# A change to a kernel

A Trainium2 kernel in Tile. Each change is traced through the code before it is run; then its result is given, and at the end why.

## The inputs

From the reference program:

~~~python
D_MODEL = 1024
BATCH = 1
SEQ = 2048
DEPTH = 1
CHUNK = 64
Q_BLOCK = 128
N_MIXERS = 2
EPS = 1e-6
NEG_INF = -1e30
N_MEM = 256
MEM_HEADS = 4
MEM_HEAD_DIM = 64
MEM_WIDTH = MEM_HEADS * MEM_HEAD_DIM
POOL_WINDOWS = (2, 4, 8, 16)
POOL_GROUPS = len(POOL_WINDOWS)
POOL_GROUP_DIM = 192
POOL_WIDTH = POOL_GROUPS * POOL_GROUP_DIM
MLA_HEADS = 6
QK_NOPE = 128
QK_ROPE = 64
V_HEAD = 128
Q_LORA = 384
KV_LORA = 256
MLA_WIDTH = MLA_HEADS * V_HEAD
ROPE_THETA = 10000.0
MIX_WIDTH = POOL_WIDTH + MEM_WIDTH
POOL_IN = POOL_WIDTH + MEM_WIDTH + MIX_WIDTH
MLA_IN = Q_LORA + KV_LORA + QK_ROPE + MEM_WIDTH + MIX_WIDTH
N_POOL_LAYERS = (DEPTH + N_MIXERS - 1) // N_MIXERS
N_MLA_LAYERS = DEPTH // N_MIXERS
kernel_name = "hybrid_pool_mla_memory_trunk"
_drawn_inputs = setup_inputs
def setup_inputs(seed: int = 0) -> dict:
    key = jax.random.key(seed)
    ks = jax.random.split(key, 20)
    f32 = jnp.float32
    def nrm(k, shape, fan_in):
        return jax.random.normal(k, shape, f32) * (fan_in ** -0.5)
    def gain(k, shape):
        return 1.0 + 0.02 * jax.random.normal(k, shape, f32)
    x = jax.random.normal(ks[0], (BATCH, SEQ, D_MODEL), f32)
    mem = jax.random.normal(ks[1], (BATCH, N_MEM, D_MODEL), f32)
    start = jax.random.randint(ks[2], (BATCH, 1), 0, 4096, dtype=jnp.int32)
    positions = (start + jnp.arange(SEQ, dtype=jnp.int32)[None, :]).astype(jnp.int32)
    return {
        "x": x,
        "mem": mem,
        "positions": positions,
        "norm_g": gain(ks[3], (DEPTH, D_MODEL)),
        "mem_norm_g": gain(ks[4], (D_MODEL,)),
        "w_mem_kv": nrm(ks[5], (DEPTH, D_MODEL, 2 * MEM_WIDTH), D_MODEL),
        "w_out": nrm(ks[6], (DEPTH, MIX_WIDTH, D_MODEL), MIX_WIDTH),
        "pool_w_in": nrm(ks[7], (N_POOL_LAYERS, D_MODEL, POOL_IN), D_MODEL),
        "pool_w_group": nrm(ks[8], (N_POOL_LAYERS, POOL_GROUPS, POOL_GROUP_DIM, POOL_GROUP_DIM), POOL_GROUP_DIM),
        "pool_scale": gain(ks[9], (N_POOL_LAYERS, POOL_WIDTH)),
        "mla_w_in": nrm(ks[10], (N_MLA_LAYERS, D_MODEL, MLA_IN), D_MODEL),
        "mla_q_norm_g": gain(ks[11], (N_MLA_LAYERS, Q_LORA)),
        "mla_w_uq": nrm(ks[12], (N_MLA_LAYERS, Q_LORA, MLA_HEADS * (QK_NOPE + QK_ROPE)), Q_LORA),
        "mla_kv_norm_g": gain(ks[13], (N_MLA_LAYERS, KV_LORA)),
        "mla_w_ukv": nrm(ks[14], (N_MLA_LAYERS, KV_LORA, MLA_HEADS * (QK_NOPE + V_HEAD)), KV_LORA),
        "final_norm_g": gain(ks[15], (D_MODEL,)),
    }
def setup_inputs(seed=0):
    import zlib
    import numpy as np
    out = dict(_drawn_inputs(seed))
    spreads = {}
    factors = {'norm_g': 5.063, 'mem_norm_g': 27.433, 'pool_scale': 21.235, 'final_norm_g': 8.17}
    for name, (base, spread) in spreads.items():
        noise = np.random.default_rng([zlib.crc32(name.encode()), seed]).standard_normal(out[name].shape)
        drawn = base * np.exp(spread * noise) if base else spread * noise
        out[name] = __import__('jax').numpy.asarray(drawn.astype(out[name].dtype))
    for name, factor in factors.items():
        out[name] = (out[name] * factor).astype(out[name].dtype)
    return out
~~~

## The kernel

This version passes the check below. Lines that stand in the diff are not repeated here, as marked.

~~~python
from contextlib import ExitStack
import concourse.bass as bass
import concourse.tile as tile
from concourse import mybir
from concourse.masks import make_identity
from concourse._compat import with_exitstack
F32 = mybir.dt.float32
F32R = mybir.dt.float32r
BF16 = mybir.dt.bfloat16
AF = mybir.ActivationFunctionType
ALU = mybir.AluOpType
AX = mybir.AxisListType
P = 128
# ... lines 14 to 19 stand in the diff
NMEM = 256
GD = 192
NJ = 6
# ... lines 23 to 43 stand in the diff
    nc.tensor.matmul(ps, lhsT=alo, rhs=bhi, start=False, stop=stop)
@with_exitstack
# ... lines 46 to 59 stand in the diff
    ps_mm = pool("ps_mm", 4, space=bass.MemoryType.PSUM)
# ... lines 61 to 76 stand in the diff
    for l in range(2):
        sp.dma_start(out=wgb[64 * l:64 * l + 64], in_=w_g[l::2, 128:192, :].rearrange("g c e -> c g e"))
    for k in range(1, KT):
# ... lines 80 to 95 stand in the diff
        for a, ps in enumerate(pss):
            for l in range(2):
                nc.tensor.matmul(ps[:, l, :], lhsT=wus[k][:, 2 * a + l, :], rhs=wga[:, 2 * a + l, :], start=l == 0,
                                 stop=False)
# ... lines 100 to 184 stand in the diff
                _split(nc, khi[r, p, h, :], klo[r, p, h, :], kf[r], "act")
# ... lines 186 to 329 stand in the diff
                                     accum_out=su[:, h:h + 1])
            rc = small.tile([P, 2], F32, name="rc")
# ... lines 332 to 423 stand in the diff
                    nc.gpsimd.tensor_scalar(h, h, ro, 1.0, ALU.mult, ALU.mult)
                else:
                    nc.scalar.mul(h, h, ro)
                store = sp if end else nc.scalar
                store.dma_start(out=out[b * BT + t * P:b * BT + (t + 1) * P, c], in_=h)
        for dh in range(2):
            cols = halves[dh]
            pss = [[ps_mm.tile([P, BT], F32, name="mm")] for _ in range(QT)]
            parts = [[slice(0, BT)] for _ in range(QT)]
# ... lines 433 to 451 stand in the diff
                    added = nc.vector.tensor_tensor(out=h, in0=ps, in1=h, op=ALU.add)
                    acc, var = sso[:, 2, t:t + 1], sso[:, dh, t:t + 1]
                    sum_sq(h, acc)
                    before = sso[:, 0, t:t + 1] if dh and not i else var if i else EPS
                    nc.vector.tensor_scalar(var, acc, 1.0 / D, before, ALU.mult, ALU.add)
                if end:
# ... lines 458 to 473 stand in the diff
    from concourse.bass_utils import run_bass_kernel_spmd as run
    a = {k: np.asarray(v) for k, v in inputs.items()}
    c = np.ascontiguousarray
    x = c(a["x"][0])
    w_in = a["pool_w_in"][0]
    pw = NJ * P
    def tiles(w):
        return w.reshape(KT, P, -1, P).transpose(2, 1, 0, 3)
    ut = w_in[:, :pw].T.reshape(4, GD, KT, P)
    ua = ut[:, :P].transpose(2, 1, 0, 3)
    ub = ut[:, P:].reshape(2, 2 * 64, KT, P).transpose(2, 1, 0, 3)
    rows = np.arange(P)[:, None] + P * np.arange(NJ)[None, :]
    win = np.asarray(WINDOWS, np.float32)[rows // GD]
    cnt = np.minimum(np.arange(1, HALO + 1, dtype=np.float32)[None, None, :], win[:, :, None])
    args = {
        "x": x,
        "xT": c(x.reshape(NB, BT, KT, P).transpose(0, 3, 2, 1)),
        "mem": c(a["mem"][0]),
        "memT": c(a["mem"][0].reshape(NMEM, 2, 4, P).transpose(1, 3, 2, 0)),
        "norm_g": c(a["norm_g"][0].reshape(KT, P).T),
        "mem_norm_g": c(a["mem_norm_g"].reshape(KT, P).T),
        "w_mem": c(a["w_mem_kv"][0].reshape(4, 2, P, 2 * NMEM).transpose(0, 2, 1, 3)),
        "w_out": c(a["w_out"][0].reshape(4, 2, P, 2, BT).transpose(0, 3, 2, 1, 4)),
        "w_in": c(tiles(w_in[:, pw:])),
        "w_uT": c(np.concatenate([ua, ub], axis=2)),
        "w_g": c(a["pool_w_group"][0]),
        "p_scale": c(a["pool_scale"][0]),
        "final_g": c(a["final_norm_g"]),
        "cinv": (1.0 / cnt).astype(np.float32),
    }
    nc = bacc.Bacc("TRN2", target_bir_lowering=False, num_devices=1)
    aps = {k: nc.dram_tensor(f"in_{k}", v.shape, mybir.dt.from_np(v.dtype), kind="ExternalInput").ap()
           for k, v in args.items()}
    aps["out"] = nc.dram_tensor("out_y", (S, D), F32, kind="ExternalOutput").ap()
    with tile.TileContext(nc, schedule_with_timeline_sim=True) as tc:
        trunk(tc, **aps)
    r = run(nc, [{f"in_{k}": v for k, v in args.items()}], core_ids=[0])
    return r.results[0]["out_y"].reshape(1, S, D)
~~~

## The check

Each version is built for the chip and then run in the instruction-level simulator with its race detector on. The run must end, and the outputs must be finite and agree with the reference within bounds. A version can fail by a data race, a semaphore race, a deadlock, NaN or inf, wrong values, a read of memory that it has not written, or a refusal by the build. The simulator fills memory that was never written with NaN and refuses most reads of bytes that still belong to an earlier tile. Tile gives a tile its slot at its first write; tiles of one tag take their slots in the order in which the code first writes them, while other ready work may be reordered; a deadlock over slots is found when the kernel is built. The race detector takes semaphore waits and drains, with what follows from them, as order. Queue order serves between TensorE's matmuls and transposes, except in the row-tile case below; on another engine it does not order a compute instruction's write after an earlier compute instruction's read, whatever the distance. It also counts as data races, when nothing orders them, two engines on one PSUM bank and 32-partition quadrant, reads included; two matmuls from different row tiles of one tiling mode into one bank and quadrant; and two Pool instructions in which different Q7 cores both read or both write the same 16 partitions, the cores being counted from each operand's start partition. A wait on an engine's compute instruction covers its earlier compute instructions. Most reads of SBUF or PSUM bytes last written under another tensor's name are refused, padding included.

## Change 1, to the kernel above

~~~diff
--- before.py
+++ after.py
@@ -14,6 +14,7 @@
 D = 1024
 S = 2048
 KT = D // P
+KH = KT // 2
 BT = 512
 NB = S // BT
 QT = BT // P
@@ -23,21 +24,17 @@
 WINDOWS = (2, 4, 8, 16)
 HALO = 16
 EPS = 1e-6
-class _InOrder:
-    def __init__(self, tc):
-        self.tc = tc
-        self.free = False
-    def dma_start(self, **kw):
-        i = self.tc.nc.sync.dma_start(**kw)
-        return i if self.free else self.tc.keep_in_program_order(i)
-def _split(nc, hi, lo, src, hi_eng):
-    if hi_eng == "pool":
-        nc.gpsimd.tensor_scalar(hi, src, 1.0, 1.0, ALU.mult, ALU.mult)
-    elif hi_eng == "act":
-        nc.scalar.copy(hi, src)
-    else:
-        nc.vector.tensor_copy(hi, src)
-    return nc.vector.tensor_tensor(out=lo, in0=src, in1=hi.bitcast(F32), op=ALU.subtract)
+N = HALO + BT
+def _cast(nc, eng, hi, src):
+    if eng == "pool":
+        return nc.gpsimd.tensor_scalar(hi, src, 1.0, 1.0, ALU.mult, ALU.mult)
+    if eng == "act":
+        return nc.scalar.copy(hi, src)
+    return nc.vector.tensor_copy(hi, src)
+def _split(nc, hi, lo, src, hi_eng, lo_eng="dve"):
+    _cast(nc, hi_eng, hi, src)
+    e = nc.gpsimd if lo_eng == "pool" else nc.vector
+    return e.tensor_tensor(out=lo, in0=src, in1=hi.bitcast(F32), op=ALU.subtract)
 def _mm3(nc, ps, ahi, alo, bhi, blo, start, stop):
     nc.tensor.matmul(ps, lhsT=ahi, rhs=bhi, start=start, stop=False)
     nc.tensor.matmul(ps, lhsT=ahi, rhs=blo, start=False, stop=False)
@@ -46,14 +43,15 @@
 def trunk(ctx, tc, x, xT, mem, memT, norm_g, mem_norm_g, w_mem, w_out, w_in, w_uT, w_g, p_scale, final_g,
           cinv, out):
     nc = tc.nc
-    sp = _InOrder(tc)
+    sp = nc.sync
     pool = lambda name, bufs, **kw: ctx.enter_context(tc.tile_pool(name=name, bufs=bufs, **kw))
     const = pool("const", 1)
-    raw = pool("raw", 4)
-    whl = pool("whl", 3)
-    big = pool("big", 1)
-    hp = pool("hp", 8)
-    zp = pool("zp", 2)
+    sl = pool("sl", 1)
+    raw = pool("raw", 3)
+    st = pool("st", 3)
+    ch = pool("ch", 4)
+    zw = pool("zw", 7)
+    up = pool("up", 3)
     sgp = pool("sgp", 2)
     att = pool("att", 2)
     small = pool("small", 4)
@@ -61,16 +59,25 @@
     ps_s = pool("ps_s", 2, space=bass.MemoryType.PSUM)
     ps_t = pool("ps_t", 2, space=bass.MemoryType.PSUM)
     dram = pool("dram", 1, space=bass.MemoryType.DRAM)
+    def raw_tile(shape=(P, D)):
+        return raw.tile(list(shape), F32, name="raw")
+    def slot(p, half, shape=(P, KH, BT), dt=F32R):
+        return sl.tile(list(shape), dt, name=f"x{p}{half}")
+    def sub(eng, o, a, b):
+        return eng.tensor_tensor(out=o, in0=a, in1=b, op=ALU.subtract)
+    def add(eng, o, a, b):
+        return eng.tensor_tensor(out=o, in0=a, in1=b, op=ALU.add)
     zeros = small.tile([P, BT], BF16, name="junk", bufs=1)
     nc.gpsimd.memset(zeros, 0.0)
     idle = ps_t.tile([P, BT], F32, name="pt")
     for _ in range(7):
         nc.tensor.matmul(idle, lhsT=zeros[:, :P], rhs=zeros, start=True, stop=True)
-    spare = [big.tile([P, KT, BT], F32, name=n).rearrange("p k t -> p (k t)") for n in ("bh", "bl")]
-    wus = [spare[k // 5][:, (k % 5) * 6 * P:(k % 5 + 1) * 6 * P].rearrange("p (g d) -> p g d", g=6) for k in range(KT)]
-    wga = spare[1][:, 18 * P:24 * P].rearrange("p (g e) -> p g e", g=4)
-    psc = spare[1][:, 24 * P:30 * P]
-    wgb = zp.tile([P, BT], F32, name="rbc", bufs=1)[:, :2 * GD].rearrange("p (a e) -> p a e", a=2)
+    spare = [slot(p, h, (P, 2048), F32) for p in (3, 4) for h in "hl"]
+    wus = [spare[k // 2][:, (k % 2) * 6 * P:(k % 2 + 1) * 6 * P].rearrange("p (g d) -> p g d", g=6) for k in range(KT)]
+    wgp = slot(7, "l", (P, 2048), F32)
+    wga = wgp[:, :6 * P].rearrange("p (g e) -> p g e", g=4)
+    psc = wgp[:, 6 * P:12 * P]
+    wgb = up.tile([P, BT], F32, name="u")[:, :2 * GD].rearrange("p (a e) -> p a e", a=2)
     for g in range(0, 4, 2):
         sp.dma_start(out=wga[:, g:g + 2], in_=w_g[g:g + 2, 0:128, :].rearrange("g c e -> c g e"))
         sp.dma_start(out=wus[0][:, g:2 + 2 * g], in_=w_uT[0, :, g:2 + 2 * g])
@@ -80,16 +87,16 @@
         sp.dma_start(out=wus[k], in_=w_uT[k])
         if k == 1:
             sp.dma_start(out=psc, in_=p_scale.rearrange("(o f) -> o f", o=1).broadcast_to([P, 4 * GD]))
-    tails = [whl.tile([P, 2, 2, GD], F32R, name=n) for n in ("whi", "wlo")]
-    for t in tails:
-        nc.vector.memset(t.bitcast(F32), 0.0)
+    tl = slot(7, "h", (P, 2048))
+    tails = [tl[:, 4 * i * GD:4 * (i + 1) * GD].rearrange("p (a l e) -> p a l e", a=2, l=2) for i in range(2)]
+    nc.vector.memset(tl[:, :8 * GD].bitcast(F32), 0.0)
     for l in range(2):
         r = slice(64 * l, 64 * l + 64)
         _split(nc, tails[0][r, :, l, :], tails[1][r, :, l, :], wgb[r], "dve")
     w_z = dram.tile([NJ, P, KT, P], F32, name="w_z")
     for k in range(KT):
         zs = wus[k].rearrange("p g d -> p (g d)")
-        ut = att.tile([P, 2, 2, P], F32R, name=("qh", "ql", "pth", "ptl")[k % 4], bufs=1)
+        ut = ch.tile([P, 2, 2, P], F32R, name=("wh", "wl")[k % 2])
         nc.scalar.copy(ut[:, 0], wus[k][:, 4:6, :])
         nc.gpsimd.tensor_tensor(out=ut[:, 1], in0=wus[k][:, 4:6, :], in1=ut[:, 0].bitcast(F32), op=ALU.subtract)
         pss = [ps_mm.tile([P, 2, GD], F32, name="mm") for _ in range(2)]
@@ -100,85 +107,71 @@
             _mm3(nc, ps, ut[:, 0, a, :], ut[:, 1, a, :], tails[0][:, a], tails[1][:, a], False, True)
         for a, ps in enumerate(pss):
             c = slice(2 * a * GD, 2 * (a + 1) * GD)
-            if k < 6:
-                nc.vector.tensor_tensor(out=zs[:, c], in0=ps.rearrange("p l e -> p (l e)"), in1=psc[:, c], op=ALU.mult)
-            else:
-                nc.scalar.copy(zs[:, c], ps.rearrange("p l e -> p (l e)"))
-                nc.gpsimd.tensor_tensor(out=zs[:, c], in0=zs[:, c], in1=psc[:, c], op=ALU.mult)
+            nc.vector.tensor_tensor(out=zs[:, c], in0=ps.rearrange("p l e -> p (l e)"), in1=psc[:, c], op=ALU.mult)
     ident = const.tile([P, P], F32, name="ident")
     make_identity(nc, ident)
     gx = const.tile([P, KT], F32, name="gx")
     nc.scalar.dma_start(out=gx, in_=norm_g)
+    gm = const.tile([P, KT], F32, name="gm")
+    nc.scalar.dma_start(out=gm, in_=mem_norm_g)
     half = const.tile([P, QT], F32, name="half")
     nc.vector.memset(half, -0.5)
     halo = const.tile([P, NJ, HALO], F32, name="halo")
     nc.vector.memset(halo, 0.0)
+    ci = const.tile([P, NJ, HALO], F32, name="ci")
     def rstd_of(ssq, n):
         v = small.tile([P, QT], F32, name="var")
         nc.vector.tensor_scalar(v[:, :n], ssq, 1.0 / D, EPS, ALU.mult, ALU.add)
         r = small.tile([P, QT], F32, name="rstd")
         nc.gpsimd.tensor_tensor(out=r[:, :n], in0=v[:, :n], in1=half[:, :n], op=ALU.pow)
         return r
-    def sum_sq(src, acc):
-        n = src.shape[-1]
-        junk = (small.tile([P, BT], BF16, name="junk", bufs=1)[:, :n] if n <= BT else
-                att.tile([P, D], BF16, name="qh", bufs=1))
-        nc.scalar.activation(out=junk, in_=src, func=AF.Square, accum_out=acc)
+    def rows_sq(src, acc):
+        t = raw_tile()
+        sp.dma_start(out=t, in_=src)
+        nc.scalar.activation(out=t, in_=t, func=AF.Square, accum_out=acc)
     def bcast_cols(r, n, dst):
         ps = ps_mm.tile([P, BT], F32, name="mm")
         for t in range(n):
-            rb = small.tile([P, P], F32, name="rb", bufs=4)
+            rb = small.tile([P, P], F32, name="rb", bufs=2)
             nc.vector.tensor_copy(rb, r[:, t:t + 1].broadcast_to([P, P]))
             nc.tensor.matmul(ps[:, t * P:(t + 1) * P], lhsT=rb, rhs=ident, start=True, stop=True)
         nc.vector.tensor_copy(dst, ps[:, :n * P])
     khi = const.tile([P, 2, 2, NMEM], F32R, name="khi")
     klo = const.tile([P, 2, 2, NMEM], F32R, name="klo")
     vhl = const.tile([P, 2, 2, 2, P], F32R, name="vhl")
-    def load_memory(store_w_z):
-        gm = const.tile([P, KT], F32, name="gm")
-        sp.dma_start(out=gm, in_=mem_norm_g)
-        mts = [raw.tile([P, 4, NMEM], F32, name="raw") for _ in range(2)]
-        for c, mt in enumerate(mts):
+    def memory():
+        mh, ml = (slot(5, h, (P, KT, NMEM)) for h in "hl")
+        ssm = small.tile([P, 2], F32, name="ssm", bufs=1)
+        for c in range(2):
+            mt = raw_tile((P, 4, NMEM))
             sp.dma_start(out=mt, in_=memT[c])
-        ws = [load_w(w_mem[c], [P, 2, BT]) for c in range(2)]
-        store_w_z(range(5))
-        ssm = small.tile([P, 2], F32, name="ssm", bufs=1)
-        for t in range(2):
-            mt = att.tile([P, D], F32, name=("pth", "ptl")[t], bufs=1)
-            sp.dma_start(out=mt, in_=mem[t * P:(t + 1) * P, :])
-            sum_sq(mt, ssm[:, t:t + 1])
-        ws += [load_w(w_mem[c], [P, 2, BT]) for c in (2, 3)]
-        store_w_z(range(5, KT))
-        return gm, mts, ws, ssm
-    def memory(gm, mts, ws, ssm, run_ahead):
-        mhl = big.tile([P, 4, 4, NMEM], F32R, name="bh")
-        for c in range(2):
-            mt = mts[c]
-            mh, ml = mhl[:, c], mhl[:, 2 + c]
             for kk in range(4):
-                g = gm[:, 4 * c + kk:4 * c + kk + 1]
-                nc.scalar.mul(mh[:, kk, :], mt[:, kk, :], g)
-                nc.vector.scalar_tensor_tensor(out=ml[:, kk, :], in0=mt[:, kk, :], scalar=g,
-                                               in1=mh[:, kk, :].bitcast(F32), op0=ALU.mult, op1=ALU.subtract)
+                k = 4 * c + kk
+                g = gm[:, k:k + 1]
+                nc.scalar.mul(mh[:, k, :], mt[:, kk, :], g)
+                nc.vector.scalar_tensor_tensor(out=ml[:, k, :], in0=mt[:, kk, :], scalar=g,
+                                               in1=mh[:, k, :].bitcast(F32), op0=ALU.mult, op1=ALU.subtract)
         pk = [pl.tile([P, NMEM], F32, name=n) for pl, n in ((ps_s, "sc"), (ps_t, "pt")) for _ in range(2)]
         for c in range(4):
-            hi, lo = ws[c]
+            wr = raw_tile((P, 2, BT))
+            sp.dma_start(out=wr, in_=w_mem[c])
             for kk in range(2):
                 k = 2 * c + kk
-                mh, ml = mhl[:, k // 4, k % 4, :], mhl[:, 2 + k // 4, k % 4, :]
+                hi, lo = chunk(wr[:, kk, :], "pool")
                 for p in range(2):
                     w = slice(p * P, (p + 1) * P)
-                    _mm3(nc, pk[p], hi[:, kk, w], lo[:, kk, w], mh, ml, k == 0, k == KT - 1)
+                    _mm3(nc, pk[p], hi[:, w], lo[:, w], mh[:, k, :], ml[:, k, :], k == 0, k == KT - 1)
                 for t in range(2):
                     w = slice(t * P, (t + 1) * P)
-                    _mm3(nc, pk[2 + t], mh[:, w], ml[:, w], hi[:, kk, NMEM:], lo[:, kk, NMEM:], k == 0, k == KT - 1)
-        run_ahead()
+                    _mm3(nc, pk[2 + t], mh[:, k, w], ml[:, k, w], hi[:, NMEM:], lo[:, NMEM:], k == 0, k == KT - 1)
+        for t in range(2):
+            rows_sq(mem[t * P:(t + 1) * P, :], ssm[:, t:t + 1])
         rm = rstd_of(ssm, 2)
-        rmb = att.tile([P, NMEM], F32, name="pr", bufs=3)
+        rmb = up.tile([P, NMEM], F32, name="u")
         bcast_cols(rm, 2, rmb)
         nc.vector.tensor_scalar_mul(rmb, rmb, 0.125)
         for p in range(2):
-            kf = att.tile([P, NMEM], F32, name="pr", bufs=3)
+            kf = att.tile([P, NMEM], F32, name="pr")
             nc.vector.tensor_tensor(out=kf, in0=pk[p], in1=rmb, op=ALU.mult)
             for h in range(2):
                 r, o = slice(64 * h, 64 * h + 64), slice(64 - 64 * h, 128 - 64 * h)
@@ -186,144 +179,191 @@
                 nc.scalar.dma_start(out=khi[o, p, h, :].bitcast(F32), in_=khi[r, p, h, :].bitcast(F32))
                 nc.scalar.dma_start(out=klo[o, p, h, :].bitcast(F32), in_=klo[r, p, h, :].bitcast(F32))
         for t in range(2):
-            vf = att.tile([P, NMEM], F32, name="pr", bufs=3)
+            vf = att.tile([P, NMEM], F32, name="pr")
             nc.vector.tensor_scalar_mul(vf, pk[2 + t], rm[:, t:t + 1])
             src = vf.rearrange("p (a h d) -> p a h d", a=2, h=2)
             for h in range(2):
                 hi, lo = slice(64 * h, 64 * h + 64), slice(64 - 64 * h, 128 - 64 * h)
                 _split(nc, vhl[:, t, :, h, hi], vhl[:, t, :, h, lo], src[:, :, h, :], "act")
-    ci = const.tile([P, NJ, HALO], F32, name="ci")
-    gf = const.tile([P, D], F32, name="gf")
-    def load_w(src, shape):
-        wr = raw.tile(shape, F32, name="raw")
-        sp.dma_start(out=wr, in_=src)
-        hi = whl.tile(shape, F32R, name="whi")
-        lo = whl.tile(shape, F32R, name="wlo")
-        _split(nc, hi, lo, wr, "pool")
+    def chunk(src, hi_eng, shape=(P, BT)):
+        hi = ch.tile(list(shape), F32R, name="wh")
+        lo = ch.tile(list(shape), F32R, name="wl")
+        _split(nc, hi, lo, src, hi_eng)
         return hi, lo
-    def load_rows(b, t, ss):
-        h = hp.tile([P, D], F32, name="h")
-        sp.dma_start(out=h, in_=x[b * BT + t * P:b * BT + (t + 1) * P, :])
-        sum_sq(h, ss[:, t:t + 1])
-        return h
-    def row_scale(ss, by_dram):
-        rb = zp.tile([P, BT], F32, name="rbc", bufs=1)
-        if not by_dram:
-            bcast_cols(rstd_of(ss, QT), QT, rb)
-            return rb
-        row = dram.tile([QT, P], F32, name="row")
-        sp.dma_start(out=row.rearrange("t p -> p t"), in_=rstd_of(ss, QT))
-        sp.dma_start(out=rb, in_=row.rearrange("t p -> (t p)").rearrange("(o f) -> o f", o=1).broadcast_to([P, BT]))
-        return rb
-    def prep_block(b, rb):
-        xh = big.tile([P, KT, BT], F32R, name="xh")
-        xl = big.tile([P, KT, BT], F32R, name="xl")
-        for c in range(4):
-            xr = (raw if b else hp).tile([P, 2, BT], F32, name="raw" if b else "h")
-            sp.dma_start(out=xr, in_=xT[b, :, 2 * c:2 * c + 2, :])
+    xs_d = dram.tile([4, KH, P, BT], F32, name="xs_d")
+    def row_scales(s):
+        ss = [small.tile([P, QT], F32, name="ss") for _ in range(2)]
+        for a in range(2):
+            for t in range(QT):
+                r0 = (2 * s + a) * BT + t * P
+                rows_sq(x[r0:r0 + P, :], ss[a][:, t:t + 1])
+        rbs = []
+        for a in range(2):
+            rb = sgp.tile([P, BT], F32, name="sg")
+            if s == 0:
+                bcast_cols(rstd_of(ss[a], QT), QT, rb)
+            else:
+                row = dram.tile([QT, P], F32, name=f"row{a}")
+                sp.dma_start(out=row.rearrange("t p -> p t"), in_=rstd_of(ss[a], QT))
+                sp.dma_start(out=rb, in_=row.rearrange("t p -> (t p)").rearrange("(o f) -> o f", o=1)
+                             .broadcast_to([P, BT]))
+            rbs.append(rb)
+        return rbs
+    def x_slots(ps):
+        return {p: (slot(p, "h"), slot(p, "l")) for p in ps}
+    def x_forms(s, k, rbs, X, later):
+        r = []
+        for kk in (k, k + KH):
+            rt = raw_tile((P, 2, BT))
+            sp.dma_start(out=rt, in_=xT[2 * s:2 * s + 2, :, kk, :].rearrange("b p t -> p b t"))
+            for a in range(2):
+                nc.vector.scalar_tensor_tensor(out=rt[:, a, :], in0=rt[:, a, :], scalar=gx[:, kk:kk + 1], in1=rbs[a],
+                                               op0=ALU.mult, op1=ALU.mult)
+            r.append(rt)
+        b11, b12, b21, b22 = r[0][:, 0, :], r[0][:, 1, :], r[1][:, 0, :], r[1][:, 1, :]
+        t1, t2, t4 = (st.tile([P, BT], F32, name="s") for _ in range(3))
+        g = nc.gpsimd
+        forms = {1: b11, 2: b21, 3: b22, 4: t4, 5: t1, 6: t2, 7: b12}
+        sub(g, t1, b12, b11)
+        sub(g, t2, b22, t1)
+        sub(g, b12, b22, b12)
+        sub(g, t4, b21, t2)
+        for p in (1, 6, 2, 5, 7, 3, 4):
+            if p in X:
+                _split(nc, X[p][0][:, k, :], X[p][1][:, k, :], forms[p], "act")
+        for i, p in enumerate(later):
+            nc.gpsimd.dma_start(out=xs_d[i, k], in_=forms[p])
+    def x_later(i, p, X):
+        for k in range(0, KH, 2):
+            rt = raw_tile((P, 2, BT))
+            sp.dma_start(out=rt, in_=xs_d[i, k:k + 2].rearrange("k p t -> p k t"))
             for kk in range(2):
-                k = 2 * c + kk
-                xk, hi, lo, g = xr[:, kk, :], xh[:, k, :], xl[:, k, :], gx[:, k:k + 1]
-                if rb is None:
-                    nc.scalar.mul(hi, xk, g)
-                    nc.vector.scalar_tensor_tensor(out=lo, in0=xk, scalar=g, in1=hi.bitcast(F32), op0=ALU.mult,
-                                                   op1=ALU.subtract)
-                else:
-                    nc.vector.scalar_tensor_tensor(out=xk, in0=xk, scalar=g, in1=rb, op0=ALU.mult, op1=ALU.mult)
-                    _split(nc, hi, lo, xk, "act")
-        return xh, xl
-    def block(b, hs, xh, xl, first=()):
-        sp.free = b > 0
-        first = list(first) + [load_w(w_in[i], [P, KT, P]) for i in ((1, 2 + NJ) if hs is None else (0, 1))]
-        scale = None
-        if hs is None:
-            ss = small.tile([P, QT], F32, name="ss")
-            hs = [load_rows(b, t, ss) for t in range(QT)]
-            first.append(load_w(w_in[3 + NJ], [P, KT, P]))
-            def store_w_z(ks):
-                for k in ks:
-                    sp.dma_start(out=w_z[:, :, k, :].rearrange("j p f -> p j f"), in_=wus[k])
-            loaded = load_memory(store_w_z)
-        def project(src):
-            hi, lo = first.pop(0) if first else load_w(src, [P, KT, P])
-            ps = ps_mm.tile([P, BT], F32, name="mm")
-            for k in range(KT):
-                _mm3(nc, ps, hi[:, k, :], lo[:, k, :], xh[:, k, :], xl[:, k, :], k == 0, k == KT - 1)
+                _split(nc, X[p][0][:, k + kk, :], X[p][1][:, k + kk, :], rt[:, kk, :], "act")
+    y_d = [dram.tile([8, P, BT], F32, name=f"y_d{b}") for b in range(NB)]
+    g_d = [dram.tile([8, P, BT], F32, name=f"g_d{b}") for b in range(NB)]
+    q_d = [dram.tile([2, 2, P, BT], F32, name=f"q_d{b}") for b in range(NB)]
+    def group(s, X, w1, w2, take, between):
+        r1, r2 = raw_tile((P, KT, P)), raw_tile((P, KT, P))
+        sp.dma_start(out=r1, in_=w1)
+        sp.dma_start(out=r2, in_=w2)
+        a11, a12, a21, a22 = r1[:, :KH], r1[:, KH:], r2[:, :KH], r2[:, KH:]
+        s1, s2, s4 = (st.tile([P, KH, P], F32, name="s") for _ in range(3))
+        g = nc.gpsimd
+        add(g, s1, a21, a22)
+        sub(g, s2, s1, a11)
+        sub(g, a21, a11, a21)
+        sub(g, s4, a12, s2)
+        forms = {1: a11, 2: a12, 3: s4, 4: a22, 5: s1, 6: s2, 7: a21}
+        bank = {}
+        def product(p, onto=None):
+            hi, lo = chunk(forms[p], "act", (P, KH, P))
+            ps = bank[p] = bank[onto] if onto else ps_mm.tile([P, BT], F32, name="mm")
+            for k in range(KH):
+                _mm3(nc, ps, hi[:, k, :], lo[:, k, :], X[p][0][:, k, :], X[p][1][:, k, :], k == 0 and not onto,
+                     k == KH - 1)
+            between()
             return ps
-        def to_branch(prod, e, cols=slice(0, BT)):
-            return _split(nc, bh[:, e, cols], bl[:, e, cols], prod, "act")
-        mq = att.tile([P, 2, 2, BT], F32R, name="mq", bufs=1)
-        sg = {}
-        y = {}
-        probs = {}
-        pts = {}
-        def mem_query(p, ps):
-            qh, ql = (zp.tile([P, HALO + BT], F32R, name="win", bufs=4)[:, :BT] for _ in range(2))
-            if scale is not None:
-                nc.vector.tensor_tensor(out=ps, in0=ps, in1=scale, op=ALU.mult)
-            _split(nc, qh, ql, ps, "act")
-            return qh, ql
-        def place_query(p, qh, ql):
-            for h in range(2):
-                r, o = slice(64 * h, 64 * h + 64), slice(64 - 64 * h, 128 - 64 * h)
-                sp.dma_start(out=mq[r, p, h, :].bitcast(F32), in_=qh[r].bitcast(F32))
-                sp.dma_start(out=mq[o, p, h, :].bitcast(F32), in_=ql[r].bitcast(F32))
-        def gate(j):
-            ps = project(w_in[2 + j])
-            sg[j] = sgp.tile([P, BT], F32, name="sg" if j < NJ else "sgm")
-            if scale is not None:
-                nc.vector.tensor_tensor(out=sg[j], in0=ps, in1=scale, op=ALU.mult)
-                ps = sg[j]
-            nc.scalar.activation(out=sg[j], in_=ps, func=AF.Silu)
-        def pooled(j):
-            ps = project(w_z[j])
-            z = zp.tile([P, HALO + BT], F32, name="z")
-            N = HALO + BT
-            nc.scalar.copy(z[:, :HALO], halo[:, j, :])
-            if scale is not None:
-                nc.vector.tensor_tensor(out=z[:, HALO:], in0=ps, in1=scale, op=ALU.mult)
-            else:
-                nc.scalar.copy(z[:, HALO:], ps)
-            if b + 1 < NB:
-                nc.scalar.copy(halo[:, j, :], z[:, BT:])
+        p1 = product(1)
+        u2 = up.tile([P, BT], F32, name="u")
+        nc.scalar.copy(u2, p1)
+        p6 = product(6)
+        add(nc.vector, u2, p6, u2)
+        take(0, 0, product(2, 1), None)
+        p5 = product(5)
+        u4 = up.tile([P, BT], F32, name="u")
+        add(nc.vector, u4, p5, u2)
+        p7 = product(7)
+        take(1, 1, p7, u4)
+        take(0, 1, product(3, 5), u2)
+        take(1, 0, product(4, 7), u2)
+    def take_query(s):
+        def take(p, a, ps, rest):
+            src = ps
+            if rest is not None:
+                src = zw.tile([P, N], F32, name="win")[:, :BT]
+                add(nc.vector, src, ps, rest)
+            qh, ql = (zw.tile([P, N], F32R, name="win")[:, :BT] for _ in range(2))
+            _split(nc, qh, ql, src, "act")
+            for i, q in enumerate((qh, ql)):
+                sp.dma_start(out=q_d[2 * s + a][p, i], in_=q.bitcast(F32))
+        return take
+    def take_gate(s, j):
+        def take(i, a, ps, rest):
+            sg = sgp.tile([P, BT], F32, name="sg")
+            if rest is not None:
+                add(nc.vector, sg, ps, rest)
+                ps = sg
+            nc.scalar.activation(out=sg, in_=ps, func=AF.Silu)
+            nc.scalar.dma_start(out=g_d[2 * s + a][j + i], in_=sg)
+        return take
+    def take_pool(s, j0):
+        zs = {}
+        def windows(j, a, z):
             g0, g1 = (P * j) // GD, (P * j + 64) // GD
             prev, off, sums = z, 0, {}
             for g in range(g1 + 1):
                 step = 1 << g
-                cur = zp.tile([P, N], F32, name="win", bufs=4)
+                cur = zw.tile([P, N], F32, name="win")
                 rows = slice(0, P) if g <= g0 else slice(64, P)
-                a = off + step
-                nc.gpsimd.tensor_tensor(out=cur[rows, a:], in0=prev[rows, a:], in1=prev[rows, off:N - step],
+                o = off + step
+                nc.gpsimd.tensor_tensor(out=cur[rows, o:], in0=prev[rows, o:], in1=prev[rows, off:N - step],
                                         op=ALU.add)
-                prev, off = cur, a
+                prev, off = cur, o
                 sums[g] = cur
-            y[j] = z, sums
-        def pooled_out(j):
-            z, sums = y.pop(j)
-            g0, g1 = (P * j) // GD, (P * j + 64) // GD
             yt = sums[g1][:, HALO:]
+            first = s == 0 and a == 0
             for g, rr in ([(g0, slice(0, P))] if g0 == g1 else [(g0, slice(0, 64)), (g1, slice(64, P))]):
-                if b == 0:
+                if first:
                     e = small.tile([P, HALO], F32, name="edge")
                     nc.vector.tensor_tensor(out=e[rr], in0=sums[g][rr, HALO:2 * HALO], in1=ci[rr, j, :], op=ALU.mult)
                 nc.vector.scalar_tensor_tensor(out=yt[rr], in0=sums[g][rr, HALO:], scalar=1.0 / WINDOWS[g],
                                                in1=z[rr, HALO:], op0=ALU.mult, op1=ALU.subtract)
-                if b == 0:
+                if first:
                     nc.vector.tensor_tensor(out=yt[rr, :HALO], in0=e[rr], in1=z[rr, HALO:2 * HALO], op=ALU.subtract)
-            nc.vector.tensor_tensor(out=yt, in0=yt, in1=sg[j], op=ALU.mult)
-            to_branch(yt, j)
-        def scores(i):
-            p, t = divmod(i, QT)
+            sp.dma_start(out=y_d[2 * s + a][j], in_=yt)
+        def take(i, a, ps, rest):
+            z = zs[i, a] = zw.tile([P, N], F32, name="win")
+            if rest is None:
+                nc.scalar.copy(z[:, HALO:], ps)
+            else:
+                add(nc.vector, z[:, HALO:], ps, rest)
+            j = j0 + i
+            if a == 0:
+                nc.gpsimd.tensor_copy(z[:, :HALO], halo[:, j, :])
+                nc.gpsimd.tensor_copy(halo[:, j, :], z[:, BT:])
+                windows(j, 0, z)
+            if (i, 0) in zs and (i, 1) in zs:
+                z = zs[i, 1]
+                nc.gpsimd.tensor_copy(z[:, :HALO], halo[:, j, :])
+                if s == 0:
+                    nc.gpsimd.tensor_copy(halo[:, j, :], z[:, BT:])
+                windows(j, 1, z)
+        return take
+    class Attention:
+        def __init__(self, s):
+            self.s = s
+            self.probs, self.pts, self.mq = {}, {}, {}
+            self.n = 0
+        def where(self, i):
+            ap, t = divmod(i, QT)
+            return 2 * self.s + ap // 2, ap % 2, t
+        def scores(self, i):
+            b, p, t = self.where(i)
+            if t == 0:
+                mq = self.mq[b, p] = att.tile([P, 2, BT], F32R, name="mq")
+                for h in range(2):
+                    r, o = slice(64 * h, 64 * h + 64), slice(64 - 64 * h, 128 - 64 * h)
+                    sp.dma_start(out=mq[r, h, :].bitcast(F32), in_=q_d[b][p, 0, r])
+                    sp.dma_start(out=mq[o, h, :].bitcast(F32), in_=q_d[b][p, 1, r])
+            mq = self.mq[b, p]
             ps = ps_s.tile([P, 2, NMEM], F32, name="sc")
             for h in range(2):
                 c = slice(t * P, (t + 1) * P)
-                m = nc.tensor.matmul(ps[:, h, :], lhsT=mq[:, p, h, c], rhs=khi[:, p, h, :], start=True, stop=False)
-                if b == 0:
-                    tc.keep_in_program_order(m)
-                nc.tensor.matmul(ps[:, h, :], lhsT=mq[:, p, h, c], rhs=klo[:, p, h, :], start=False, stop=True)
+                nc.tensor.matmul(ps[:, h, :], lhsT=mq[:, h, c], rhs=khi[:, p, h, :], start=True, stop=False)
+                nc.tensor.matmul(ps[:, h, :], lhsT=mq[:, h, c], rhs=klo[:, p, h, :], start=False, stop=True)
             nm = small.tile([P, 2], F32, name="nm")
             nc.vector.tensor_reduce(out=nm, in_=ps, axis=AX.X, op=ALU.max, negate=True)
-            pr = att.tile([P, 2, NMEM], F32, name="pr", bufs=3)
+            pr = att.tile([P, 2, NMEM], F32, name="pr")
             su = small.tile([P, 2], F32, name="su")
             for h in range(2):
                 nc.scalar.activation(out=pr[:, h, :], in_=ps[:, h, :], func=AF.Exp, bias=nm[:, h:h + 1],
@@ -332,92 +372,79 @@
             nc.vector.reciprocal(rc, su)
             for h in range(2):
                 nc.vector.tensor_scalar_mul(pr[:, h, :], pr[:, h, :], rc[:, h:h + 1])
-            probs[i] = pr
-        def transposes(i):
+            self.probs[i] = pr
+        def transposes(self, i):
             u, v = divmod(i, 2)
             if v == 0:
-                pts[u] = (att.tile([P, 4, NMEM], F32R, name="pth", bufs=1), att.tile([P, 4, NMEM], F32R, name="ptl", bufs=1))
-            pr = probs.pop(i)
+                self.pts[u] = tuple(att.tile([P, 4, NMEM], F32R, name=n, bufs=1) for n in ("pth", "ptl"))
+            pr = self.probs.pop(i)
             ps = ps_t.tile([P, 4, P], F32, name="pt")
             for h in range(2):
                 for kt in range(2):
                     nc.tensor.transpose(ps[:, 2 * h + kt, :], pr[:, h, kt * P:(kt + 1) * P], ident)
             c = slice(v * P, (v + 1) * P)
-            _split(nc, pts[u][0][:, :, c], pts[u][1][:, :, c], ps, "act")
-        def mix_values(u):
-            p, hf = divmod(u, 2)
-            th, tl = pts.pop(u)
-            ps = ps_mm.tile([P, 2, NMEM], F32, name="mm")
+            _split(nc, self.pts[u][0][:, :, c], self.pts[u][1][:, :, c], ps, "act")
+        def mix(self, u):
+            b, p, t = self.where(2 * u)
+            th, tl = self.pts.pop(u)
+            ps = ps_s.tile([P, 2, NMEM], F32, name="sc")
             for h in range(2):
                 for kt in range(2):
                     n = 2 * h + kt
-                    for half_p in (th, tl):
-                        nc.tensor.matmul(ps[:, h, :], lhsT=vhl[:, kt, p, h, :], rhs=half_p[:, n, :],
-                                         start=kt == 0 and half_p is th, stop=kt == 1 and half_p is tl)
-            c = slice(hf * NMEM, (hf + 1) * NMEM)
-            pm = att.tile([P, NMEM], F32, name="pr", bufs=3)
+                    for part in (th, tl):
+                        nc.tensor.matmul(ps[:, h, :], lhsT=vhl[:, kt, p, h, :], rhs=part[:, n, :],
+                                         start=kt == 0 and part is th, stop=kt == 1 and part is tl)
+            pm = att.tile([P, NMEM], F32, name="pr")
             for h in range(2):
                 r, o = slice(64 * h, 64 * h + 64), slice(64 - 64 * h, 128 - 64 * h)
                 nc.vector.tensor_copy(pm[r], ps[o, h, :])
                 nc.vector.tensor_tensor(out=pm[r], in0=ps[r, h, :], in1=pm[r], op=ALU.add)
-            nc.vector.tensor_tensor(out=pm, in0=pm, in1=sg[NJ + p][:, c], op=ALU.mult)
-            return to_branch(pm, NJ + p, c)
-        order = [("q", 0), ("q", 1), ("g", 6), ("g", 7)]
-        for j in range(NJ - 1, -1, -1):
-            order += [("g", j), ("z", j)] if b == 0 and j == NJ - 1 else [("z", j), ("g", j)]
-        qs = []
-        for s, (kind, j) in enumerate(order):
-            d = s
-            if b == 0:
-                d -= 3
-                if s == 4:
-                    def run_ahead():
-                        first.append(load_w(w_in[2 + j], [P, KT, P]))
-                        for p in range(2):
-                            place_query(p, *qs[p])
-                    memory(*loaded, run_ahead)
-            if b == 0 and s == 6:
-                sp.dma_start(out=ci, in_=cinv)
-                sp.dma_start(out=gf, in_=final_g.rearrange("(o d) -> o d", o=1).broadcast_to([P, D]))
-            if s == 4:
-                bh, bl = (big.tile([P, KT, BT], F32R, name=n) for n in ("bh", "bl"))
-            if kind == "q":
-                qs.append(project(w_in[j]))
-                if b:
-                    place_query(j, *mem_query(j, qs[j]))
-                elif s == 1:
-                    scale = row_scale(ss, False)
-                    qs = [mem_query(p, qs[p]) for p in range(2)]
-            else:
-                {"g": gate, "z": pooled}[kind](j)
-            if s >= 7 and kind == "g":
-                pooled_out(j + 1)
-            if 0 <= d - 4 < 8:
-                transposes(d - 4)
-            if d >= 6 and d % 2 == 0 and d < 14:
-                mixed = mix_values((d - 6) // 2)
-            if 0 <= d - 2 < 8:
-                scores(d - 2)
-            if b + 1 < NB and s >= 11:
-                if s == 11:
-                    ss = small.tile([P, QT], F32, name="ss")
-                    nxt = []
-                if s < 15:
-                    nxt.append(load_rows(b + 1, s - 11, ss))
-                else:
-                    sp.free = True
-                    rb = row_scale(ss, True)
-        pooled_out(0)
+            sp.dma_start(out=y_d[b][NJ + p][:, t * P:t * P + NMEM], in_=pm)
+        def step(self):
+            n = self.n
+            self.n += 1
+            if n < 16:
+                self.scores(n)
+            if 1 <= n < 17:
+                self.transposes(n - 1)
+            if n >= 2 and n % 2 == 0 and n < 18:
+                self.mix((n - 2) // 2)
+    halves = [slice(0, BT), slice(BT, D)]
+    def load_rows(b):
+        hs = [att.tile([P, D], F32, name=n, **({} if n == "mq" else {"bufs": 1})) for n in ("mq", "mq", "pth", "ptl")]
+        for t in range(QT):
+            sp.dma_start(out=hs[t], in_=x[b * BT + t * P:b * BT + (t + 1) * P, :])
+        return hs
+    def branch(b, e, bh, bl):
+        rt = raw_tile((P, 2, BT))
+        sp.dma_start(out=rt[:, 0, :], in_=y_d[b][e])
+        sp.dma_start(out=rt[:, 1, :], in_=g_d[b][e])
+        nc.vector.tensor_tensor(out=rt[:, 0, :], in0=rt[:, 0, :], in1=rt[:, 1, :], op=ALU.mult)
+        _split(nc, bh[e // KH][:, e % KH, :], bl[e // KH][:, e % KH, :], rt[:, 0, :], "act")
+    def sum_sq(src, acc):
+        junk = small.tile([P, BT], BF16, name="junk", bufs=1)[:, :src.shape[-1]]
+        nc.scalar.activation(out=junk, in_=src, func=AF.Square, accum_out=acc)
+    def last_gain():
+        gs = []
+        for c in halves:
+            gs.append(up.tile([P, BT], F32, name="u"))
+            sp.dma_start(out=gs[-1], in_=final_g[c].rearrange("(o d) -> o d", o=1).broadcast_to([P, BT]))
+        return gs
+    def project_out(b, slots, order, gf, between):
         end = b == NB - 1
+        bh = [slot(p, "h") for p in slots]
+        bl = [slot(p, "l") for p in slots]
+        hs = load_rows(b)
         sso = small.tile([P, 3, QT], F32, name="sso", bufs=2)
-        halves = [slice(0, BT), slice(BT, D)]
         def finish(t):
             ro = small.tile([P, 1], F32, name="rstdo")
             nc.gpsimd.tensor_tensor(out=ro, in0=sso[:, 1, t:t + 1], in1=half[:, :1], op=ALU.pow)
             for c in halves if end else [slice(0, D)]:
                 h = hs[t][:, c]
                 if not end:
-                    nc.vector.scalar_tensor_tensor(out=h, in0=h, scalar=ro, in1=gf[:, c], op0=ALU.mult, op1=ALU.mult)
+                    for n, g in zip(halves, gf):
+                        nc.vector.scalar_tensor_tensor(out=h[:, n], in0=h[:, n], scalar=ro, in1=g, op0=ALU.mult,
+                                                       op1=ALU.mult)
                 elif c.start:
                     nc.vector.tensor_scalar_mul(h, h, ro)
                 elif t < QT - 1:
@@ -433,19 +460,21 @@
             if end and dh:
                 pss[-1] = [ps_s.tile([P, 2, NMEM], F32, name="sc").rearrange("p a k -> p (a k)")[:, :NMEM] for _ in range(2)]
                 parts[-1] = [slice(0, NMEM), slice(NMEM, BT)]
-            for group in ((3,), (2,), (1, 0)):
-                ws = {c: load_w(w_out[c, dh], [P, 2, BT]) for c in group}
+            for ic, c in enumerate(order):
+                if dh == 0:
+                    for e in (2 * c, 2 * c + 1):
+                        branch(b, e, bh, bl)
+                wr = raw_tile((P, 2, BT))
+                sp.dma_start(out=wr, in_=w_out[c, dh])
+                ws = [chunk(wr[:, kk, :], "pool") for kk in range(2)]
+                between()
                 for t in range(QT):
                     tk = slice(t * P, (t + 1) * P)
                     for ps, n in zip(pss[t], parts[t]):
-                        for c in group:
-                            for kk in (1, 0):
-                                k = 2 * c + kk
-                                _mm3(nc, ps, bh[:, k, tk], bl[:, k, tk], ws[c][0][:, kk, n], ws[c][1][:, kk, n],
-                                     k == 7, k == 0)
-            if dh == 0 and b + 1 < NB:
-                with tc.issue_after(mixed.ins):
-                    nxt = nxt, *prep_block(b + 1, rb)
+                        for kk in range(2):
+                            e = 2 * c + kk
+                            _mm3(nc, ps, bh[e // KH][:, e % KH, tk], bl[e // KH][:, e % KH, tk], ws[kk][0][:, n],
+                                 ws[kk][1][:, n], ic == 0 and kk == 0, ic == 3 and kk == 1)
             for t in range(QT):
                 for i, (ps, n) in enumerate(zip(pss[t], parts[t])):
                     h = hs[t][:, cols][:, n]
@@ -458,16 +487,63 @@
                     with tc.issue_after(added.ins):
                         for n in parts[t]:
                             h = hs[t][:, cols][:, n]
-                            (nc.vector if dh else nc.gpsimd).tensor_tensor(out=h, in0=h, in1=gf[:, cols][:, n], op=ALU.mult)
+                            (nc.vector if dh else nc.gpsimd).tensor_tensor(out=h, in0=h, in1=gf[dh][:, n], op=ALU.mult)
                 if dh and t:
                     with tc.issue_after(added.ins):
                         finish(t - 1)
         finish(QT - 1)
-        return nxt if b + 1 < NB else None
-    first = [load_w(w_in[0], [P, KT, P])]
-    prep = None, *prep_block(0, None), first
-    for b in range(NB):
-        prep = block(b, *prep)
+    for k in range(KT):
+        sp.dma_start(out=w_z[:, :, k, :].rearrange("j p f -> p j f"), in_=wus[k])
+    memory()
+    rbs = row_scales(0)
+    ALL = (1, 6, 2, 5, 7, 3, 4)
+    X = x_slots(ALL)
+    for k in range(KH):
+        x_forms(0, k, rbs, X, ())
+    sp.dma_start(out=ci, in_=cinv)
+    PAIRS = [("q", 0), ("z", 4), ("g", 4), ("z", 2), ("g", 6), ("g", 2), ("z", 0), ("g", 0)]
+    ORDER = (2, 3, 1, 0)
+    def project_in(s, X, last):
+        at = Attention(s)
+        count = [0]
+        def between():
+            count[0] += 1
+            if count[0] > 9 and count[0] % 2 == 0 and at.n < 18:
+                at.step()
+        for i, (kind, j) in enumerate(PAIRS):
+            if kind == "q":
+                group(s, X, w_in[0], w_in[1], take_query(s), between)
+            elif kind == "g":
+                group(s, X, w_in[2 + j], w_in[3 + j], take_gate(s, j), between)
+            else:
+                group(s, X, w_z[j], w_z[j + 1], take_pool(s, j), between)
+            if i == 6:
+                last()
+    state = {}
+    def scales():
+        state["rb"] = row_scales(1)
+    project_in(0, X, scales)
+    rbs = state["rb"]
+    work = []
+    X = x_slots((1, 6, 2))
+    for k in range(KH):
+        work.append(lambda k=k: x_forms(1, k, rbs, X, (5, 7, 3, 4)))
+    def some():
+        if work:
+            work.pop(0)()
+    gf = last_gain()
+    project_out(0, (5, 7), ORDER, gf, some)
+    X.update(x_slots((5, 7)))
+    for i, p in ((0, 5), (1, 7)):
+        work.append(lambda i=i, p=p: x_later(i, p, X))
+    project_out(1, (3, 4), ORDER, gf, some)
+    X.update(x_slots((3, 4)))
+    for i, p in ((2, 3), (3, 4)):
+        x_later(i, p, X)
+    project_in(1, X, lambda: None)
+    gf = last_gain()
+    project_out(2, (5, 7), ORDER, gf, lambda: None)
+    project_out(3, (3, 4), ORDER, gf, lambda: None)
 def kernel(**inputs):
     import numpy as np
     import concourse.bacc as bacc
~~~

### Trace

1. Hunks in order.
- Constants and helpers: `_cast` and `_split` change, and `sp` becomes plain `nc.sync`.
- Pools: `sl` (14 names), `raw` 3, `st` 3, `ch` 4, `zw` 7, `up` 3, `sgp` 2, `att` 2.
- Startup: the weight tiles move into `x3*`, `x4*`, `x7*`; `ut` moves to `ch`.
- `memory` is rewritten around slots `x5h/x5l`.
- `row_scales`, `x_forms`, `x_later` and `group` are new: a seven-product scheme over two blocks, with DRAM tiles `xs_d, y_d, g_d, q_d`.
- The take functions, `Attention`, `branch`, `last_gain` and `project_out` replace the per-block code.
- The driver runs `project_in(0)`, `project_out(0)`, `project_out(1)`, `project_in(1)`, `project_out(2)`, `project_out(3)`.

2. Space, in bytes per partition.
- const: 512+32+32+32+384+384+3·4096 = 13664.
- sl: 14·8192 = 114688. raw 12288. st 6144. ch 4·2·2048 = 16384. zw 7·2112 = 14784. up 6144. sgp 4096.
- att: mq 8192, pr 4096, pth and ptl 8192, so 20480.
- small: var 128, rstd 128, junk 1024, rb 1024, ssm 32, ss 128, nm/su/rc 384, edge 256, sso 128, rstdo 128, so 3360.
- The sum is 212032. The Trainium skill's SBUF page leaves about 208 KiB, about 212,800 bytes, so about 800 bytes remain. PSUM is 4+2+2 = 8 banks. It fits.

3. Is the algebra right? With t1=b12−b11, t2=b22−t1, t4=b21−t2, form 7=b22−b12, s1=a21+a22, s2=s1−a11, form 7=a11−a21, s4=a12−s2:
- C11 = P1+P2 by `product(2, 1)`.
- u2 = P1+P6 and u4 = u2+P5. C22 = P7+u4.
- C12 = P5+P3+u2 and C21 = P7+P4+u2.

These match the Winograd identities with the sign of t4 folded in. `start` is `k == 0 and not onto`, so an onto product adds to its bank. The stop flag of the earlier group does nothing, as the Trainium skill's PSUM page states.

4. Does startup read unwritten bytes? `wus[k]` occupies (k%2)·768 to +768 of a 2048-wide slot, all loaded. `psc` is 768 wide, in 768..1535 of `x7l`. The tails take 0..1535 of `x7h`, and `memset(tl[:, :8 * GD])` covers them. The w_z store follows the scaled write. This closes.

5. The `win` ring. Per z group the order is z00, its curs, z11, z01, curs, z10, curs, then the curs of z11. The most held at once is z11 + z10 + 4 curs = 6 of 7. For j=4, g0=2 and g1=3: yt rows 0..63 of `sums[3]` are written from `sums[2]` before use. The offsets 1, 3, 7, 15 stay below 16. Halo: a=0 copies its tail and a=1 then reads it, for i=0 and i=1. No fault here.

6. Attention: 8 groups × 7 products = 56 `between` calls. Steps run at the even counts 10..56, 24 chances for 18 steps, so all mixes are issued before `project_out(0)`.

7. The `sg` tag has two slots. Who holds them, and until when? `row_scales` writes `rb = sgp.tile([P, BT], F32, name="sg")` twice. For s=0 the readers are the `x_forms(0, k, ...)` calls, issued before any gate; those release. For s=1, `if i == 6: last()` calls `scales()`, so both rbs tiles are first written after group `("z", 0)`. One group remains, i=7, `("g", 0)`, and its `take_gate` needs four more `sg` tiles. The readers of the s=1 rbs are `x_forms(1, k, rbs, X, ...)`, traced only from `some()` inside `project_out(0)`, the last with k=3. First writes of a tag follow code order, so the gate tiles of group 7 come after both rbs tiles and must wait until x_forms k=3 has read them.

8. Can x_forms(1, 0..3) nevertheless complete ahead of those gates? Its targets are slots x1, x6, x2, whose last readers in group 7 are products 1, 6, 2. None of these needs an `sg` slot, so the slots alone do not close a cycle. The other resources have to be followed.

9. State of group 7 with gates stuck:
- P1 and P2 sit in bank A, unread by `take(0, 0, ...)`, since its `activation(out=sg, in_=ps)` has no slot.
- P6 was read into u2, so bank B frees. P5 is in bank C, was read for u4, and P3 was added onto it; C waits for take(0,1).
- P7 is in bank D, waiting for take(1,1). Product 4 onto D cannot write until that read. Its `wh/wl` chunk can be made and then stays held.
- The `up` slots: u2 and u4 are held, one is free.

10. `project_out(0)` then allocates four `mm` banks. Only B is free, so t=0 of c=2 gets B and t=1 waits. The two chunks of c=2 (kk=0,1) are therefore never released, for they are read by every t. The `wh` ring of 4 holds product 4's chunk and these two; c=3 kk=0 takes the fourth, and kk=1 cannot be written. So the `raw` tile of c=3's `wr` is stuck. At c=1, branches 2 and 3 can pass through the remaining `raw` slots, and `wr` of c=1 then takes another and sticks, for its chunks have no slot either. That leaves one `raw` slot. The `some()` that follows is x_forms(1, 2), which needs two: `r[0]` is held for the subtractions with `r[1]`, and `r[1]` has no slot. k=3 never gets one.

11. A second, independent chain confirms it. At c=0, `branch(0, 0)` and `branch(0, 1)` each take a `raw` tile with the y_d load. They then need `g_d[b][e]` for e=0,1, which the stuck gates of group 7 write. Two of the three `raw` slots are held, and x_forms k=3, later in the `raw` order, needs two at once. It is the last reader of rbs. The cycle is gates → sg slots → x_forms k=3 → raw slots → branch(0) → g_d → gates.

12. Can reordering escape? The order of first writes within each tag is fixed by the code, and both chains use only that order, the slot counts and data dependences. No schedule gives x_forms k=3 its tiles before branch 0. `last_gain` also wants two `up` slots with one free, a side effect of the same block.

13. Remaining places, briefly. `load_rows` uses two `mq` slots plus `pth` and `ptl` after attention's reads. In `project_in(1)` `last` is a no-op, so the fault is confined to s=0. `finish` reads gf pieces matching `halves`. No earlier certain fault was found; operands of gpsimd are in SBUF only.

14. Weighing: the algebra, space and halo handling hold. The two s=1 scale tiles held in `sgp` across the last gate group close a slot cycle on every schedule, and it would be met while building. The forecast is a deadlock over slots. What remains against it is a miscount of the held rings, though step 11 needs only `sgp` = 2 and `raw` = 3.

Verdict before the run: it deadlocks (chance of passing: 6 in 100).

### Result

The version deadlocked.

~~~text
DeadlockException: Deadlock detected!
Tile mq_3088 (needed by I-3092, InstDMACopy from kernel.py::416) is waiting for a slot of tag 'mq' (without tag= or offset=, a tile's tag is its name) of pool 'att' (bufs=2); all of that tag's slots are held by mq_2591, mq_2592.
Tile pth_3090 (needed by I-3094, InstDMACopy from kernel.py::416) is waiting for a slot of tag 'pth' (without tag= or offset=, a tile's tag is its name) of pool 'att' (bufs=1); all of that tag's slots are held by pth_2593.
Tile ptl_3091 (needed by I-3095, InstDMACopy from kernel.py::416) is waiting for a slot of tag 'ptl' (without tag= or offset=, a tile's tag is its name) of pool 'att' (bufs=1); all of that tag's slots are held by ptl_2594.
Tile sg_2494 (needed by I-2495, InstActivation from kernel.py::296) is waiting for a slot of tag 'sg' (without tag= or offset=, a tile's tag is its name) of pool 'sgp' (bufs=2); all of that tag's slots are held by sg_2414, sg_2422.
Tile u_2585 (needed by I-2586, InstDMACopy from kernel.py::431) is waiting for a slot of tag 'u' (without tag= or offset=, a tile's tag is its name) of pool 'up' (bufs=3); all of that tag's slots are held by u_2458, u_2514, u_2583.
Tile mm_2601 (needed by I-2657, InstMatmult from kernel.py::39) is waiting for a slot of tag 'mm' (without tag= or offset=, a tile's tag is its name) of pool 'ps_mm' (bufs=4); all of that tag's slots are held by mm_2445, mm_2501, mm_2520, mm_2600.
Tile wh_2693 (needed by I-2695, InstTensorScalarPtr from kernel.py::30) is waiting for a slot of tag 'wh' (without tag= or offset=, a tile's tag is its name) of pool 'ch' (bufs=4); all of that tag's slots are held by wh_2557, wh_2618, wh_2622, wh_2689.
Tile raw_2772 (needed by I-2773, InstDMACopy from kernel.py::218) is waiting for a slot of tag 'raw' (without tag= or offset=, a tile's tag is its name) of pool 'raw' (bufs=3); all of that tag's slots are held by raw_2687, raw_2758, raw_2768.
[cut]
~~~

## Trying a fix

Steps 7 to 10 found this: sg_2414 and sg_2422 are the second `row_scales` pair, gate tile sg_2494 waits, and wh_2693 and raw_2772 follow. The printed list is cut. The repair must write that pair after the last gates, so `last()` moves behind the loop.

~~~diff
--- before.py
+++ after.py
@@ -518,6 +518,5 @@
             else:
                 group(s, X, w_z[j], w_z[j + 1], take_pool(s, j), between)
-            if i == 6:
-                last()
+        last()
     state = {}
     def scales():
~~~

All gate tiles now precede the scale pair and free their slots through the `g_d` stores, so banks, chunks and `branch` loads can proceed; `x_forms` then waits only on earlier work. Slot counts and the 212032 bytes stay. `gf` holds two `up` slots, but `project_out` can finish without the third. The risk is a race or wrong value in the much rewritten rest, never yet simulated. Chance of passing: 66 in 100.

The patched version stopped with an error in the simulator.

~~~text
RuntimeError: I-769: start=False matmul into mm_732 outside an open accumulation group in that PSUM bank (none started, already stopped, or the data belongs to another group): missing start=True?
~~~

### A second try, on top of the first

The first fault is gone: the build finished and the simulator ran, which shows a second fault that the deadlock hid. I-769 is a matmul with start=False into mm_732, likely the first product(2, 1). In `group`, `product(1)` ends its bank's group, since `stop` is `k == KH - 1` for every product; the onto product then sends `k == 0 and not onto`, False, into a closed group. Products 3 onto 5 and 4 onto 7 repeat the slip. The change's `bank[onto]` line set it off. Dropping the early stops would leave `u2`, `u4` and `take(1, 1, ...)` reading open groups. A repair that needs no such read gives each product its own closed group and carries sums in SBUF: P2+P1, P3+u4, P4+(u2+P7). The seven products remain.

~~~diff
--- before.py
+++ after.py
@@ -255,11 +255,9 @@
         sub(g, s4, a12, s2)
         forms = {1: a11, 2: a12, 3: s4, 4: a22, 5: s1, 6: s2, 7: a21}
-        bank = {}
-        def product(p, onto=None):
+        def product(p):
             hi, lo = chunk(forms[p], "act", (P, KH, P))
-            ps = bank[p] = bank[onto] if onto else ps_mm.tile([P, BT], F32, name="mm")
+            ps = ps_mm.tile([P, BT], F32, name="mm")
             for k in range(KH):
-                _mm3(nc, ps, hi[:, k, :], lo[:, k, :], X[p][0][:, k, :], X[p][1][:, k, :], k == 0 and not onto,
-                     k == KH - 1)
+                _mm3(nc, ps, hi[:, k, :], lo[:, k, :], X[p][0][:, k, :], X[p][1][:, k, :], k == 0, k == KH - 1)
             between()
             return ps
@@ -267,7 +265,7 @@
         u2 = up.tile([P, BT], F32, name="u")
         nc.scalar.copy(u2, p1)
+        take(0, 0, product(2), u2)
         p6 = product(6)
         add(nc.vector, u2, p6, u2)
-        take(0, 0, product(2, 1), None)
         p5 = product(5)
         u4 = up.tile([P, BT], F32, name="u")
@@ -275,6 +273,7 @@
         p7 = product(7)
         take(1, 1, p7, u4)
-        take(0, 1, product(3, 5), u2)
-        take(1, 0, product(4, 7), u2)
+        add(nc.vector, u2, p7, u2)
+        take(0, 1, product(3), u4)
+        take(1, 0, product(4), u2)
     def take_query(s):
         def take(p, a, ps, rest):
~~~

Every product now starts and stops its own group, and the four outputs are still P1+P2, P1+P6+P5+P3, P1+P6+P7+P4 and P1+P6+P5+P7. Each group takes seven `mm` tiles in turn, but each is freed by vector or scalar reads that need no later bank; `up` still needs two tiles and the byte total stays. A query adds one short-lived `win` tile. Races or unwritten reads in the later, still unsimulated code are the main risk. Chance of passing: 66 in 100.

The patched version passed the check.

The run confirms that both patches together end, with values in bounds, no race and no refusal; neither was run on a chip. The first cures the slot cycle but gives up tracing the scales before the last group. The second cures the refusal for the check, giving up accumulation onto an earlier product's bank for extra vector adds. The first forecast's "All gate tiles now precede the scale pair" holds for s=0; the gates of `project_in(1)` follow it.

## Why change 1 failed

Two rules decide the case. The first is stated with the check: tiles of one tag are first written in code order. Before the change, `sg` served gates alone and the scales had another tag, `rbc`, so no gate waited behind a scale tile. After it, the second scale pair holds both `sg` slots before the last gate group, and its readers wait through the `wh` and `raw` slots on those gates.

The second showed only once the build finished: for matmuls called as in this kernel, the simulator takes one with `start=False` only into an accumulation group that is open in that bank. Before the change, each product was one chain over `KT`, started at `k == 0` and stopped at `k == KT - 1`, so nothing was added after a stop. The Trainium skill's PSUM page gives `last_mm` no observable effect on hardware and lets a later matmul add where the bits are set. By that page the chip would have accumulated, so this refusal is the check's.

Moving `last()` behind the loop ends the slot cycle. Starting a group of its own for every product and carrying the sums in SBUF satisfies the second rule.

On a chip. The build stops while the instructions are being ordered, so no program exists and nothing reaches a chip.

The trace in hindsight. The forecast was right about the deadlock. Step 7 decided it, and steps 9 and 10 match the message: three banks held by group 7 plus one by `project_out(0)`, `wh` full at c=3, `raw` short at an `x_forms` call.

Step 11's separate chain through `branch(0, 0)` and `branch(0, 1)` follows from the code, but the message shows the stop at an earlier `raw` wait.

Step 3 took the stop flag as harmless. That holds for the hardware by the page it cites, but the simulator enforces open groups, and its refusal of the onto products came next. The final pass bears out the seven-product identities, though with separate banks. Step 13 looked for other faults and missed this one. The window ring of step 5 also got through, in the patched version.

To carry over. When a change first writes tiles of a shared tag early for a consumer traced much later, list every later tile of that tag traced before the consumer, and check whether the consumer waits, over slots or over data, on what those tiles produce. Also hold each `start` and `stop` flag against the check's rule, not only the hardware's.
